# A change to a kernel

A Trainium2 kernel in Tile. Each change is traced through the code before it is run; then its result is given, and at the end why.

## The inputs

From the reference program:

~~~python
D_MODEL = 1024
BATCH = 1
SEQ = 1024
DEPTH = 1
D_MIX = 2 * D_MODEL
D_A = D_MIX // 2
D_B = D_MIX - D_A
A_GROUPS = 8
A_GROUP_DIM = D_A // A_GROUPS
A_CHUNK = 128
B_HEADS = 4
B_DK = D_B // 2 // B_HEADS
B_DV = D_B // B_HEADS
B_GATE_RANK = 16
B_GATE_TAU = 16.0
B_CHUNK = 64
D_IN = 3 * D_A + 2 * B_HEADS * B_DK + 2 * D_B + B_GATE_RANK
EPS = 1e-6
_first_inputs = first_inputs
_narrow_inputs = first_inputs
D_PLE = 256
M_HEADS = 4
M_HEAD_DIM = 128
M_WIDTH = M_HEADS * M_HEAD_DIM
M_CONV = 5
M_CHUNK = 64
N_GATE = 4 * M_HEADS
A_HEADS = 8
A_KV_HEADS = 2
A_HEAD_DIM = 64
A_WIDTH = A_HEADS * A_HEAD_DIM
A_KV_WIDTH = A_KV_HEADS * A_HEAD_DIM
A_GROUP = A_HEADS // A_KV_HEADS
WINDOW = 128
A_BLOCK = 128
MIX_WIDTH = M_WIDTH + A_WIDTH
IN_WIDTH = 4 * M_WIDTH + N_GATE + A_WIDTH + 2 * A_KV_WIDTH
D_FF = ((-(-8 * D_MODEL // 3) + 255) // 256) * 256
ALPHA = (2 * DEPTH) ** 0.25
BETA = (8 * DEPTH) ** -0.25
LN_EPS = 1e-5
MH_EPS = 1e-6
_first_inputs_2 = second_inputs
def setup_inputs(seed=0):
    out = dict(first_inputs(seed))
    for name, value in second_inputs(seed + 1).items():
        if name != "x":
            out[name + "_2"] = value
    for name, value in third_inputs(seed + 2).items():
        if name != "x":
            out[name + "_3"] = value
    return out
def setup_inputs(seed=0):
    import zlib
    import numpy as np
    out = dict(_drawn_inputs(seed))
    spreads = {}
    factors = {}
    for name, (base, spread) in spreads.items():
        noise = np.random.default_rng([zlib.crc32(name.encode()), seed]).standard_normal(out[name].shape)
        drawn = base * np.exp(spread * noise) if base else spread * noise
        out[name] = __import__('jax').numpy.asarray(drawn.astype(out[name].dtype))
    for name, factor in factors.items():
        out[name] = (out[name] * factor).astype(out[name].dtype)
    return out
~~~

## The kernel

This version passes the check below. Parts that the changes do not touch are left out, as marked.

~~~python
import math
from contextlib import ExitStack
import numpy as np
import concourse.bass as bass
import concourse.tile as tile
from concourse import mybir
from concourse.masks import make_identity
F32 = mybir.dt.float32
F32R = mybir.dt.float32r
U32 = mybir.dt.uint32
AF = mybir.ActivationFunctionType
ALU = mybir.AluOpType
AX = mybir.AxisListType
PSUM = bass.MemoryType.PSUM
DRAM = bass.MemoryType.DRAM
S = 1024
D = 1024
P = 128
NT = S // P
KT = D // P
KP = 2
NW = 6
PASS = 0.64
class Core:
    def __init__(self, ctx, tc):
        self.tc = tc
        self.nc = nc = tc.nc
        self.const = ctx.enter_context(tc.tile_pool(reuse_waits="tile", name="const", bufs=1))
        self.wpool = ctx.enter_context(tc.tile_pool(reuse_waits="tile", name="wpool", bufs=NW))
        self.rawpool = ctx.enter_context(tc.tile_pool(reuse_waits="tile", name="rawpool", bufs=2))
        self.tpool = ctx.enter_context(tc.tile_pool(reuse_waits="tile", name="tpool", bufs=4))
        self.ps_mm = ctx.enter_context(tc.tile_pool(name="ps_mm", bufs=2, space=PSUM))
        self.ps_tr = ctx.enter_context(tc.tile_pool(name="ps_tr", bufs=2, space=PSUM))
        self.ps_mx = ctx.enter_context(tc.tile_pool(name="ps_mx", bufs=3, space=PSUM))
        self.ps_pv = ctx.enter_context(tc.tile_pool(name="ps_pv", bufs=1, space=PSUM))
        self.dram = ctx.enter_context(tc.tile_pool(name="scratch", bufs=1, space=DRAM))
        self.idn = self.const.tile([P, P], F32, name="idn", tag="idn")
        make_identity(nc, self.idn)
        self.expo = self.const.tile([P, 64], F32, name="expo", tag="expo")
        nc.vector.memset(self.expo, -0.5)
        self.small = ctx.enter_context(tc.tile_pool(reuse_waits="tile", name="small", bufs=4))
    def rsqrt(self, ap, n, parts=P):
        self.nc.gpsimd.tensor_tensor(ap, ap, self.expo[:parts, :n], op=ALU.pow)
    def piece(self, src, n=512, kp=KP, scale=None, scale2=1.0):
        nc = self.nc
        w = self.wpool.tile([P, 2, kp, n], F32R, name="w", tag="w")
        raw = self.rawpool.tile([P, kp, n], F32, name="wraw", tag="wraw")
        nc.sync.dma_start(raw, src)
        if scale is None:
            nc.scalar.copy(w[:, 1], raw)
            nc.vector.tensor_sub(w[:, 0], raw, w[:, 1].bitcast(F32))
        else:
            for k in range(kp):
                nc.scalar.activation(w[:, 1, k], raw[:, k], AF.Copy, scale=scale[:, k:k + 1])
                nc.vector.scalar_tensor_tensor(
                    w[:, 0, k], raw[:, k], scale[:, k:k + 1], w[:, 1, k].bitcast(F32),
                    op0=ALU.mult, op1=ALU.subtract)
        return w
    def slab(self, src, k0=0, k1=KT, c0=0, n=512, kp=KP, scale=None):
        out = []
        for k in range(k0, k1, kp):
            w = self.piece(src[:, k:k + kp, c0:c0 + n], n, kp,
                           None if scale is None else scale[:, k - k0:k - k0 + kp])
            for j in range(kp):
                out.append((w[:, 1, j], w[:, 0, j]))
        return out
    def new_T(self, kt=KT):
        hi, lo = [], []
        for h in range(2):
            hi.append(self.tpool.tile([P, kt, 512], F32R, name="Thi", tag="T"))
            lo.append(self.tpool.tile([P, kt, 512], F32R, name="Tlo", tag="T"))
        return hi, lo
    def put_T(self, T, m, src, k0=0, kt=KT):
        nc = self.nc
        hi, lo = T[0][m // 4], T[1][m // 4]
        cs = slice((m % 4) * P, (m % 4) * P + P)
        for j in range(0, kt, 4):
            nk = min(4, kt - j)
# ... lines 79 to 98 stand in the diff
    def fm_steps(self, T, W, half, ps, c0, n, k0=0, every=3):
        nc = self.nc
        hi, lo = T[0][half], T[1][half]
        K = len(W)
        for k in range(K):
            wh, wl = W[k][0][:, c0:c0 + n], W[k][1][:, c0:c0 + n]
            nc.tensor.matmul(ps, wh, hi[:, k0 + k], start=k == 0, stop=False)
            nc.tensor.matmul(ps, wh, lo[:, k0 + k], start=False, stop=False)
            nc.tensor.matmul(ps, wl, hi[:, k0 + k], start=False, stop=k == K - 1)
            if k % every == every - 1 and k < K - 1:
                yield PASS * every, 0.0
    def fm(self, *a, **k):
        run(self.fm_steps(*a, **k))
    def mm_ps(self, parts=P, n=512):
        t = self.ps_mm.tile([P, 512], F32, name="mm", tag="mm")
        return t[:parts, :n]
    def mx_ps(self):
        return self.ps_mx.tile([P, 512], F32, name="mx", tag="mx")
    def bc_row(self, pool, src, n=D, tag=None, bufs=None):
        t = pool.tile([P, n], F32, name="bc", tag=tag, **({} if bufs is None else {"bufs": bufs}))
        self.nc.sync.dma_start(t, src.to_broadcast([P, n]))
        return t
    def ln_stats(self, src, n, st, scale=1.0, eps=1e-6):
# ... lines 122 to 124 left out
        for j in range(nb):
            nc.vector.bn_stats(bn[:, j], src[:, j * (n // nb):(j + 1) * (n // nb)])
        nc.vector.bn_aggr(st, bn)
        nc.vector.tensor_scalar(st[:, 1:2], st[:, 1:2], eps, scale, op0=ALU.add, op1=ALU.mult)
        self.rsqrt(st[:, 1:2], 1)
def run(gen):
    for _ in gen:
        pass
def chain(*gens):
    for g in gens:
        yield from g
def after(ready, gen):
    while not ready():
        yield 0.0, 2.0
    yield from gen
class Stream:
    def __init__(self, gen, total):
        self.gen, self.total, self.spent, self.ready, self.over = gen, total, 0.0, 0.0, False
    def step(self, t):
        r = next(self.gen, StopIteration)
        if r is StopIteration:
            self.over = True
            return t
        self.spent += r[0]
        self.ready = t + r[0] + r[1]
        return t + r[0]
def weave(*streams, back=()):
    goal = {id(s): (0.0, s.total) for s in streams}
    goal.update({id(s): (s.spent, max(share, 0.1)) for s, share in back})
    for s in [*streams, *(s for s, _ in back)]:
        s.ready = 0.0
    t = 0.0
    while any(not s.over for s in streams):
        live = [s for s in [*streams, *(s for s, _ in back)] if not s.over]
        ready = [s for s in live if s.ready <= t] or [min(live, key=lambda s: s.ready)]
        s = min(ready, key=lambda s: (s.spent - goal[id(s)][0]) / goal[id(s)][1])
        t = s.step(max(t, s.ready))
def block1(c, i, x1_out):
    nc, tc = c.nc, c.tc
    EPS = 1e-6
    cols, rows = i["cols"], i["rows"]
    with ExitStack() as ctx:
        pc = ctx.enter_context(tc.tile_pool(reuse_waits="tile", name="b1c", bufs=1))
        stage = ctx.enter_context(tc.tile_pool(reuse_waits="tile", name="b1s", bufs=2))
        a_scr = c.dram.tile([NT, P, D], F32, name="a_scr", tag="a_scr")
        b_scr = c.dram.tile([NT, P, D], F32, name="b_scr", tag="b_scr")
        sctx = ExitStack()
        ps_ = sctx.enter_context(tc.tile_pool(reuse_waits="tile", name="b1p", bufs=2))
        preb = c.bc_row(ps_, rows["pre"], tag="pre", bufs=1)
        T = c.new_T()
        for m in range(NT):
            xt = ps_.tile([P, D], F32, name="xt", tag="xt")
            nc.sync.dma_start(xt, i["x"][m])
            jk = ps_.tile([P, D], F32, name="xs", tag="xs")
            ss = c.small.tile([P, 1], F32, name="ss", tag="ss")
            nc.scalar.activation(jk, xt, AF.Square, accum_out=ss)
            nc.vector.tensor_scalar(ss, ss, 1.0 / D, EPS, op0=ALU.mult, op1=ALU.add)
# ... lines 182 to 195 left out
        W = c.slab(i["w_lr"], n=16, kp=8)
        for half in range(2):
# ... lines 198 to 200 left out
        with ExitStack() as actx:
            pa = actx.enter_context(tc.tile_pool(reuse_waits="tile", name="b1a", bufs=1))
# ... lines 203 to 207 left out
                pt = c.ps_tr.tile([P, 4, P], F32, name="pt", tag="tr")
# ... lines 209 to 214 left out
            for j in range(2):
                W = c.slab(i["w_av"][j])
# ... lines 217 to 225 left out
            for j in range(2):
                W = c.slab(i["w_au"][j])
# ... lines 228 to 242 left out
            for j in range(2):
                W = c.slab(i["w_ag"][j])
# ... lines 245 to 253 left out
        with ExitStack() as gctx:
            pg = gctx.enter_context(tc.tile_pool(reuse_waits="tile", name="b1g", bufs=2))
# ... lines 256 to 295 left out
            def project(h, e1, e2, al):
                W = c.slab(i["w_qkv"][h])
# ... lines 298 to 317 left out
            def attend(h, qe, ke, qa, v, al):
                nonlocal nsc
                o = pg.tile([P, NT, 256], F32, name="o", tag="o", bufs=1)
                ss = pg.tile([P, NT], F32, name="oss", tag="oss")
# ... lines 322 to 329 left out
                    kt = c.ps_tr.tile([P, 4, P], F32, name="pt", tag="tr")
# ... lines 331 to 362 left out
            def gate_out(h, o, ss):
                W = c.slab(i["w_bg"][h], n=256, kp=4)
# ... lines 365 to 380 left out
        with ExitStack() as octx:
            po_ = octx.enter_context(tc.tile_pool(reuse_waits="tile", name="b1o", bufs=1))
            acc = [po_.tile([P, D], F32, name=f"acc{m}", tag=f"acc{m}") for m in range(NT)]
            postb = c.bc_row(po_, rows["post"], tag="postb")
            for part, scr in enumerate((a_scr, b_scr)):
                T = c.new_T()
                for m in range(NT):
                    xt = po_.tile([P, D], F32, name="xt", tag="xt", bufs=2)
                    nc.sync.dma_start(xt, scr[m])
                    c.put_T(T, m, xt)
                for j in range(2):
                    W = c.slab(i["w_out"][j], k0=8 * part, k1=8 * part + 8, scale=bng if part else None)
# ... lines 393 to 401 left out
            for m in range(NT):
                xt = po_.tile([P, D], F32, name="xt", tag="xt", bufs=2)
                nc.sync.dma_start(xt, i["x"][m])
                jk = po_.tile([P, D], F32, name="xs", tag="xs", bufs=2)
                ss = c.small.tile([P, 1], F32, name="ss", tag="ss")
# ... lines 407 to 414 left out
ALPHA = 2.0 ** 0.25
# ... lines 416 to 423 left out
def mlstm(c, i, T, mix_scr):
    nc, tc = c.nc, c.tc
    cols = i["cols"]
    with ExitStack() as ctx:
        pc = ctx.enter_context(tc.tile_pool(reuse_waits="tile", name="m_c", bufs=1))
# ... lines 429 to 449 left out
        with ExitStack() as rctx:
            pr = rctx.enter_context(tc.tile_pool(reuse_waits="tile", name="m_r", bufs=1))
            W = c.slab(i["w2_gates"], n=P, kp=8)
# ... lines 453 to 508 left out
                pt = c.ps_tr.tile([P, NT, 36], F32, name="pt", tag="tr")
# ... lines 510 to 512 left out
        pg = ctx.enter_context(tc.tile_pool(reuse_waits="tile", name="m_g", bufs=1))
# ... lines 514 to 519 left out
        def project(h):
            W = c.slab(i["w2_head"][h])
# ... lines 522 to 545 left out
        def mix(h, q, k, v1, to):
# ... lines 547 to 590 left out
            C = None
            for n in range(NT):
# ... lines 593 to 597 left out
                pt = c.ps_tr.tile([P, 4, P], F32, name="pt", tag="tr")
# ... lines 599 to 602 left out
                C = step(0, n, C, w[0][:, n], kf)
            C = None
            for n in range(NT - 1, -1, -1):
                C = step(1, n, C, w[1][:, n], kb[:, n])
# ... lines 607 to 624 left out
def window_attention(c, i, T, mix_scr, qkv):
    nc, tc = c.nc, c.tc
    q, k, v = qkv
    with ExitStack() as ctx:
        pa = ctx.enter_context(tc.tile_pool(reuse_waits="tile", name="w_a", bufs=2))
# ... lines 630 to 644 left out
        for n in range(NT):
            b0, b1 = max(n - 1, 0), min(n + 2, NT)
            nk = (b1 - b0) * P
# ... lines 648 to 652 left out
            for h in range(8):
                lo = 64 * (h // 4)
# ... lines 655 to 662 left out
                pt = c.ps_tr.tile([P, 4, P], F32, name="pt", tag="tr")
# ... lines 664 to 678 left out
def block2(c, i, T, x1_scr, x3_scr):
    nc, tc = c.nc, c.tc
    cols, rows = i["cols"], i["rows"]
    mix_scr = c.dram.tile([NT, P, D], F32, name="mix_scr", tag="mix_scr")
    with ExitStack() as ctx:
        pq = ctx.enter_context(tc.tile_pool(reuse_waits="tile", name="w_q", bufs=1))
# ... lines 685 to 687 left out
        W = c.slab(i["w2_akv"], n=256, kp=4)
        for half in range(2):
# ... lines 690 to 696 left out
        W = c.slab(i["w2_aq"])
        q = [pq.tile([P, S], F32, name=f"aq{f}") for f in range(4)]
        for half in range(2):
# ... lines 700 to 704 left out
    with ExitStack() as ctx:
        po = ctx.enter_context(tc.tile_pool(reuse_waits="tile", name="b2o", bufs=1))
        acc = [po.tile([P, D], F32, name=f"acc{m}", tag=f"acc{m}") for m in range(NT)]
        T3 = c.new_T()
        T4 = c.new_T()
        with ExitStack() as wctx:
            stage = wctx.enter_context(tc.tile_pool(reuse_waits="tile", name="b2s", bufs=2))
            mng = stage.tile([P, 4], F32, name="mng", bufs=1)
            nc.sync.dma_start(mng, cols["mlstm_norm_g_2"])
            g1 = c.bc_row(stage, rows["ln1_g_2"], tag="g1", bufs=1)
            b1 = c.bc_row(stage, rows["ln1_b_2"], tag="b1", bufs=1)
            for m in range(NT):
                xt = stage.tile([P, D], F32, name="xt", tag="xt")
# ... lines 718 to 720 left out
            for j in range(2):
                W = c.slab(i["w2_out"][j], k0=0, k1=4, scale=mng) + c.slab(i["w2_out"][j], k0=4, k1=8)
                for m in range(NT):
                    ps = c.mm_ps()
                    c.tm(T3, W, m, ps, 0, 512)
                    a = acc[m][:, j * 512:(j + 1) * 512]
                    nc.vector.scalar_tensor_tensor(a, a, ALPHA, ps, op0=ALU.mult, op1=ALU.add)
            for m in range(NT):
                st = c.small.tile([P, 2], F32, name="st", tag="st")
                c.ln_stats(acc[m], D, st, eps=1e-5)
                ln_apply(c, acc[m], st, g1, b1)
                c.put_T(T4, m, acc[m])
        with ExitStack() as fctx:
            pf = fctx.enter_context(tc.tile_pool(reuse_waits="tile", name="b2f", bufs=2))
            def up(g):
                W = c.slab(i["w2_ffn_in"][g])
                hid = ([], [])
                for half in range(2):
                    hh = pf.tile([P, 2, 512], F32R, name="hh", tag=f"hh{half}")
                    hl = pf.tile([P, 2, 512], F32R, name="hl", tag=f"hl{half}")
                    for f in range(2):
                        pg = c.mm_ps()
# ... lines 743 to 745 left out
                        pu = c.mm_ps()
                        c.fm(T4, W, half, pu, 256 + f * P, P)
                        nc.vector.tensor_mul(sg, sg, pu)
                        nc.scalar.copy(hh[:, f], sg)
# ... lines 750 to 753 left out
            def down(g, hid):
                W = [c.slab(i["w2_ffn_out"][j], k0=2 * g, k1=2 * g + 2) for j in range(2)]
                for m in range(NT):
                    for j in range(2):
                        ps = c.mm_ps()
                        c.tm(hid, W[j], m, ps, 0, 512)
                        a = acc[m][:, j * 512:(j + 1) * 512]
                        if g == 0:
                            nc.vector.scalar_tensor_tensor(a, a, ALPHA, ps, op0=ALU.mult, op1=ALU.add)
# ... lines 763 to 769 left out
        with ExitStack() as lctx:
            pl = lctx.enter_context(tc.tile_pool(reuse_waits="tile", name="b2l", bufs=1))
            ph, plo = [], []
            for half in range(2):
# ... lines 774 to 777 left out
                nc.scalar.copy(h_, raw)
# ... lines 779 to 782 left out
            rb = {r: c.bc_row(pl, rows[r], tag=r) for r in ("ln2_g_2", "ln2_b_2", "ln_in_g_3", "ln_in_b_3")}
            for j in range(2):
                W = c.slab(i["w2_ple_gate"][j])
                Wp = c.slab(i["w2_ple_proj"][j], k0=0, k1=2)
                for m in range(NT):
                    ps = c.mm_ps()
                    c.tm(T4, W, m, ps, 0, 512)
                    tg = pl.tile([P, 512], F32, name="tg", tag="tg", bufs=2)
                    nc.scalar.activation(tg, ps, AF.Tanh, scale=0.5)
                    ps = c.mm_ps()
                    c.tm(PT, Wp, m, ps, 0, 512)
                    nc.vector.scalar_tensor_tensor(tg, tg, 1.0, ps, op0=ALU.add, op1=ALU.mult)
                    a = acc[m][:, j * 512:(j + 1) * 512]
                    nc.vector.scalar_tensor_tensor(a, tg, 0.5, a, op0=ALU.mult, op1=ALU.add)
            T5 = c.new_T()
            for m in range(NT):
                for g, b in (("ln2_g_2", "ln2_b_2"), ("ln_in_g_3", "ln_in_b_3")):
                    st = c.small.tile([P, 2], F32, name="st", tag="st")
                    c.ln_stats(acc[m], D, st, eps=1e-5)
                    ln_apply(c, acc[m], st, rb[g], rb[b])
                nc.sync.dma_start(x3_scr[m], acc[m])
                c.put_T(T5, m, acc[m])
# ... lines 805 to 810 stand in the diff
    names = ("gc", "ngc", "b", "nb", "be", "kd", "eg")
    out = {n: pc.tile([P, NT, 8], F32, name="c_" + n, tag="c_" + n) for n in names}
    R = 36
    with ExitStack() as ctx:
        pr = ctx.enter_context(tc.tile_pool(reuse_waits="tile", name="g_r", bufs=1))
        alog = pr.tile([P, 1], F32, name="alog")
        nc.sync.dma_start(alog, cols["a_log_3"])
        dtb = pr.tile([P, 1], F32, name="dtb")
        nc.sync.dma_start(dtb, cols["dt_bias_3"])
        nc.scalar.activation(alog, alog, AF.Exp)
        nc.vector.tensor_scalar_mul(alog, alog, -1.0)
        W = c.slab(i["w3_ab"], n=P, kp=8)
# ... lines 823 to 828 left out
        for half in range(2):
            ps = c.mm_ps()
# ... lines 831 to 838 left out
        nc.scalar.activation(t1, t1, AF.Exp, scale=-1.0)
        nc.scalar.activation(t1, t1, AF.Ln, bias=1.0)
        nc.vector.scalar_tensor_tensor(ga, ga, 0.0, t1, op0=ALU.max, op1=ALU.add)
# ... lines 842 to 845 left out
        nc.vector.tensor_tensor_scan(gc, rs, ga, 0.0, op0=ALU.mult, op1=ALU.add)
        nc.scalar.activation(gb, gb, AF.Tanh, scale=0.5)
        nc.vector.tensor_scalar(gb, gb, 1.0, 0.5, op0=ALU.add, op1=ALU.mult)
        gv = gc.rearrange("p (n c) -> p n c", c=64)
        nc.vector.tensor_sub(t1.rearrange("p (n c) -> p n c", c=64), gv[:, :, 63:64].to_broadcast([R, 16, 64]), gv)
# ... lines 851 to 862 left out
        nc.sync.dma_start(gl, l_scr.rearrange("a b -> (a b)")[None, :].to_broadcast([P, 8 * 16]))
        nc.sync.dma_start(g_scr[0:4], gc[0:4])
        for src, dst in ((gc, "gc"), (gb, "b"), (be, "be"), (rs, "eg"), (t1, "kd")):
            tt = pr.tile([R, S], F32, name="tt", tag="tt", bufs=2)
            nc.vector.tensor_copy(tt[0:32], src[0:32])
            nc.vector.tensor_copy(tt[32:36][:, ::-1], src[32:36])
            if dst == "gc":
                nc.sync.dma_start(g_scr[4:8], tt[32:36])
            pt = c.ps_tr.tile([P, NT, 36], F32, name="pt", tag="tr")
            for n in range(NT):
                nc.tensor.transpose(pt[:, n], tt[:, n * P:(n + 1) * P], c.idn[:R, :R])
            for d in range(2):
                ds_, ps_ = slice(4 * d, 4 * d + 4), slice(32 * d, 32 * d + 4)
                nc.vector.tensor_copy(out[dst][:, :, ds_], pt[:, :, ps_])
                if dst in ("gc", "b"):
                    nc.vector.tensor_scalar_mul(out["n" + dst][:, :, ds_], pt[:, :, ps_], -1.0)
    return out
class Gdn:
    def __init__(self, c, i, T, pc):
# ... lines 882 to 887 stand in the diff
        self.g_scr = c.dram.tile([8, S], F32, name="g_scr", tag="g_scr")
        self.l_scr = c.dram.tile([8, 16], F32, name="l_scr", tag="l_scr")
        self.rq = pc.tile([P, 4, NT], F32, name="rq")
        self.convw = pc.tile([P, 5, 12], F32, name="convw3")
        nc.sync.dma_start(self.convw, i["cols"]["conv_w_3"])
        self.ones = pc.tile([P, 1], F32, name="ones")
        nc.vector.memset(self.ones, 1.0)
        self.gl = pc.tile([P, 8, 16], F32, name="gl")
        self.cols = gdn_gates(c, i, T, pc, self.g_scr, self.l_scr, self.gl)
    def zslab(self, stage):
        c, nc = self.c, self.c.nc
        W = c.slab(self.i["w3_z"])
        for m in range(NT):
            ps = c.mm_ps()
            yield from c.tm_steps(self.T, W, m, ps, 0, 512)
            z = stage.tile([P, 512], F32, name="z", tag="nGr")
            nc.scalar.activation(z, ps, AF.Silu)
            nc.sync.dma_start(self.z_scr[m], z)
            yield 2 * PASS, 0.0
    def masks(self, pool):
# ... lines 908 to 918 left out
        for d in range(2):
            for h in range(4):
                nc.sync.dma_start(self.rec_d[d, h][:, :, 0:P].rearrange("m p n -> p m n"),
                                  zero[:, None, :].to_broadcast([P, NT, P]))
    def stage1(self, h, pool, raws):
        c, nc, T = self.c, self.c.nc, self.T
        W = c.slab(self.i["w3_qkv"][h], n=384)
        fmt = []
        for j in range(3):
            raw = raws[(3 * h + j) % len(raws)]
            for half in range(2):
                ps = c.mm_ps()
                yield from c.fm_steps(T, W, half, ps, j * P, P)
                nc.scalar.copy(raw[:, 2 + half * 512:514 + half * 512], ps)
                yield 2 * PASS, 0.0
            cv = pool.tile([P, S], F32, name="cv", tag=f"cv{j}")
            f = j * 4 + h
            nc.scalar.activation(cv, raw[:, 0:S], AF.Copy, scale=self.convw[:, 0, f:f + 1])
            for t in range(1, 5):
                nc.vector.scalar_tensor_tensor(cv, raw[:, t:t + S], self.convw[:, t, f:f + 1], cv,
                                               op0=ALU.mult, op1=ALU.add)
            nc.scalar.activation(cv, cv, AF.Silu)
            fmt.append(cv)
        self.projected.add(h)
# ... lines 943 to 946 left out
        pn = c.mx_ps()
        for j, t in enumerate((q, k)):
            for half in range(2):
                sq = pool.tile([P, 512], F32, name="sq", tag="z")
                nc.scalar.activation(sq, t[:, half * 512:half * 512 + 512], AF.Square)
                for m in range(4):
                    x = j * NT + half * 4 + m
                    nc.tensor.matmul(pn[:, x:x + 1], sq[:, m * P:(m + 1) * P], self.ones, start=True, stop=True)
        nc.vector.tensor_scalar_add(rr.rearrange("p a b -> p (a b)"), pn[:, :2 * NT], 1e-6)
        c.rsqrt(rr.rearrange("p a b -> p (a b)"), 2 * NT)
        nc.vector.tensor_scalar_mul(self.rq[:, h], rr[:, 0], P ** -0.5)
        cl = self.cols
        yield 0.3, 6.0
        def decays(m):
            gr = pool.tile([P, 2, 2 * P], F32, name="gr", tag="gr")
            ts = slice(m * P, (m + 2) * P)
            nc.sync.dma_start(gr, self.g_scr.rearrange("(d h) n -> h d n", d=2)[h, None, :, ts].to_broadcast([P, 2, 2 * P]))
            gm = pool.tile([P, 3, 2, P], F32, name="gm", tag="gm", bufs=2)
            gv = gr.rearrange("p d (x n) -> p d x n", n=P)
            for x in range(2):
                nc.gpsimd.tensor_add(gm[:, 0:2, x], gv[:, 0, None, x].to_broadcast([P, 2, P]), self.mAQ)
            nc.gpsimd.tensor_add(gm[:, 2], gv[:, 1], self.mB[:, None, :].to_broadcast([P, 2, P]))
# ... lines 969 to 975 left out
            pv = c.ps_tr.tile([P, 4, P], F32, name="pt", tag="tr")
# ... lines 977 to 981 left out
            pt = c.ps_tr.tile([P, 4, P], F32, name="pt", tag="tr")
# ... lines 983 to 988 left out
            pt = c.ps_tr.tile([P, 4, P], F32, name="pt", tag="tr")
# ... lines 990 to 1012 left out
    def invert(self, b, pool):
        c, nc = self.c, self.c.nc
        X = pool.tile([P, 32, 32], F32, name="iX", tag="iX")
        pr = pool.tile([P, 16 * 31], F32, name="ip", tag="ip")
        where = [(d, hh, k, ((d * 2 + hh) * 4 + k) * 8) for d in range(2) for hh in range(2) for k in range(4)]
        for d, hh, k, p0 in where:
            nc.sync.dma_start(X[p0:p0 + 8], self.rec_d[d, 2 * b + hh][:, 32 * k:32 * k + 32,
                                                                     P + 32 * k:P + 32 * k + 32])
        nc.gpsimd.affine_select(X, X, pattern=[[1, 32], [-1, 32]], compare_op=ALU.is_gt, fill=0.0, base=0,
                                channel_multiplier=0)
        nc.gpsimd.memset(X.rearrange("p a b -> p (a b)")[:, 0:1024:33], 1.0)
        for r in range(1, 32):
            row = pool.tile([P, 32], F32, name="irow", tag="irow", bufs=2)
            nc.vector.tensor_copy(row[:, 0:r], X[:, r, 0:r])
            for c0 in range(0, r, 16):
                n = min(16, r - c0)
                v = pr[:, :n * (r - c0)].rearrange("p (a b) -> p a b", a=n)
                nc.vector.tensor_mul(v, X[:, c0:r, c0:c0 + n].rearrange("p j c -> p c j"),
                                     row[:, None, c0:r].to_broadcast([P, n, r - c0]))
                nc.vector.tensor_reduce(X[:, r, c0:c0 + n], v, axis=AX.X, op=ALU.add)
            if r % 4 == 0:
                yield 0.0, 5.0
        for d, hh, k, p0 in where:
            nc.sync.dma_start(self.rec_d[d, 2 * b + hh][:, 32 * k:32 * k + 32, 32 * k:32 * k + 32], X[p0:p0 + 8])
        yield 0.0, 0.0
# ... lines 1038 to 1044 left out
    def scan(self, h, d, pool, O, seen, done):
# ... lines 1046 to 1058 left out
        def prep(m, rs_, xl):
# ... lines 1060 to 1064 left out
            yield 0.0
            pP = c.ps_tr.tile([P, 512], F32, name="pt", tag="tr")[:, :64]
            nc.tensor.matmul(pP, L, halves(XT, 32), start=True, stop=True)
            Pm = self.Pz[d, h % 2]
            for b in (slice(0, P),) if d else (slice(0, 32), slice(64, 96)):
                nc.scalar.copy(halves(Pm, 32)[b], pP[b].rearrange("p (a b) -> p a b", b=32))
            kd = L
            (nc.scalar.mul if d else nc.gpsimd.tensor_scalar_mul)(kd, k, cl["kd"][:, m, r:r + 1])
            nc.scalar.activation(k, k, AF.Copy, scale=cl["be"][:, m, r:r + 1])
            yield 0.11
            pZ = c.ps_tr.tile([P, 512], F32, name="pt", tag="tr")[:, :64]
# ... lines 1076 to 1082 left out
            yield 0.11
            pt = c.ps_tr.tile([P, 512], F32, name="pt", tag="tr")
            nc.tensor.matmul(pt[:, 0:P], F, v, start=True, stop=True)
            nc.tensor.matmul(pt[:, P:2 * P], k, F, start=True, stop=True)
            if d == 0:
                nc.scalar.copy(v, pt[:, 0:P])
            else:
                nc.scalar.activation(v, pt[:, 0:P], AF.Copy, scale=cl["b"][:, m, r:r + 1])
            nc.vector.tensor_copy(rs_[:, 0:384].rearrange("p (a b) -> p a b", b=192)[:, :, 0:64],
                                  pt[:, P:2 * P].rearrange("p (a b) -> p a b", b=64))
            yield 0.43
        nxt = load(0)
        O = O(h)
        yield 0.0, 3.0
        for cost in prep(*nxt):
            yield cost, 1.0
        for n in range(NT):
# ... lines 1100 to 1105 left out
            for x in range(2):
# ... lines 1107 to 1109 left out
                if St is None:
                    nc.gpsimd.memset(o, 0.0)
                else:
# ... lines 1113 to 1115 left out
                    nc.vector.scalar_tensor_tensor(u[me], ps[me, 0:P], s, u[me], op0=ALU.mult, op1=ALU.add)
                    e = cl["eg"][me, m, r:r + 1]
                    if (h, m, j) in seen:
                        nc.vector.scalar_tensor_tensor(o, ps[ot, 0:P], e, o, op0=ALU.mult, op1=ALU.add)
                    else:
                        nc.scalar.activation(o, ps[ot, 0:P], AF.Copy, scale=e)
                seen.add((h, m, j))
                yield 0.21 + next(more, 0.0), 1.2
# ... lines 1124 to 1128 left out
                if St is None:
                    nc.vector.tensor_copy(Sn, ps[:, 0:P])
                else:
                    nc.vector.scalar_tensor_tensor(Sn, St, self.gl[:, r, 2 * m + j:2 * m + j + 1], ps[:, 0:P],
                                                   op0=ALU.mult, op1=ALU.add)
                St = Sn
                if x:
                    nc.vector.tensor_add(O[:, m], O[:, m], ps[:, P:2 * P])
                yield 0.21 + 0.21 * x + next(more, 0.0), 1.2
        done(h)
    def scans(self, hs, pool, mix_scr):
        c, nc = self.c, self.c.nc
        O, seen, left = {}, set(), {h: 2 for h in hs}
        def out(h):
            if h not in O:
                O[h] = pool.tile([P, NT, P], F32, name="O", tag=f"O{h % 2}")
            return O[h]
        def done(h):
# ... lines 1147 to 1153 stand in the diff
                nc.scalar.activation(jk, o[:, m], AF.Square, accum_out=ss[:, m:m + 1])
            rq = self.rq[:, h]
            t = pool.tile([P, NT], F32, name="gt", tag="gt")
            nc.vector.tensor_mul(t, rq, rq)
            nc.vector.tensor_mul(ss, ss, t)
# ... lines 1159 to 1171 stand in the diff
        self.colm = pc.tile([P, 3, 32], F32, name="colm")
        nc.sync.dma_start(self.colm, i["k_colmask"])
    def vslab(self, pool):
        c, nc = self.c, self.c.nc
        W = c.slab(self.i["w3_nav"])
        for m in range(NT):
            if m % 4 == 0:
                v = pool.tile([P, 4, 512], F32, name="nvs", tag="nV")
            ps = c.mm_ps()
            yield from c.tm_steps(self.T, W, m, ps, 0, 512)
            nc.scalar.copy(v[:, m % 4], ps)
            if m % 4 == 3:
                nc.sync.dma_start(self.v_scr[(m - 3) * P:(m + 1) * P].rearrange("(x p) n -> p x n", p=P), v)
            yield 2 * PASS, 0.0
    def stream(self, p, pool, mix_scr):
        c, nc, T = self.c, self.c.nc, self.T
        W = c.slab(self.i["w3_naqk"][p], n=256, kp=4)
        q = pool.tile([P, S], F32, name="nq", tag="nq")
        k = pool.tile([P, S], F32, name="nk", tag="nk")
        for half in range(2):
            sl = slice(half * 512, half * 512 + 512)
            ps = c.mm_ps()
            yield from c.fm_steps(T, W, half, ps, 0, P)
            nc.scalar.mul(q[:, sl].rearrange("p (j r c) -> p r j c", j=4, r=8),
                          ps.rearrange("p (r j c) -> p r j c", r=8, j=4), 0.125)
            yield 2 * PASS, 0.0
            ps = c.mm_ps()
# ... lines 1199 to 1204 stand in the diff
            for j in range(4):
                nc.sync.dma_start(V[32 * r:32 * r + 32, :, j], vs[r, NA_SPAN[j]:NA_SPAN[j] + 32])
        o = pool.tile([P, 8, 2, 64], F32, name="no", tag="no")
        kr0, nr = (0, 4), (11, 12)
        def biases(e, half):
            t = pool.tile([P, 12, 48], F32, name="nGr", tag="nGr")
            n = nr[half]
            r0 = 4 if half == 0 else 0
            nc.sync.dma_start(t[:, :n], self.i["rpb_q"][2 * p + e][:, r0:r0 + n])
            nc.gpsimd.tensor_add(t[:, :n], t[:, :n], self.rowm[:, half, :n, None].to_broadcast([P, n, 48]))
            bb = []
            for kind, s0 in enumerate((16, 8, 0)):
                b = pool.tile([P, 12, 32], F32, name="nB", tag="nB", bufs=3)
                nc.gpsimd.tensor_add(b[:, :n], t[:, :n, s0:s0 + 32],
                                     self.colm[:, kind, None, :].to_broadcast([P, n, 32]))
# ... lines 1220 to 1222 left out
        def scores(i):
            e, half, j = i // 8, i // 4 % 2, i % 4
            lo, x = 64 * e, i % 8
# ... lines 1226 to 1231 left out
            nk = n * 32
            ps = c.mx_ps()
            qv = q[lo:lo + 64, x * P:(x + 1) * P]
            kv = k.rearrange("p (r c) -> p r c", c=64)[lo:lo + 64, kr0[half]:kr0[half] + n, NA_SPAN[j]:NA_SPAN[j] + 32]
            nc.tensor.matmul(ps[:, :nk], qv, kv, start=True, stop=True)
            s = pool.tile([P, 384], F32, name="ns", tag="ns", bufs=3)
            nc.vector.tensor_tensor_reduce(s[:, :nk], ps[:, :nk], st["B"][(0, 1, 1, 2)[j]], 1.0, -3e38,
                                           op0=ALU.add, op1=ALU.max, accum_out=mx[:, x:x + 1])
            nc.vector.tensor_scalar_mul(nm[:, x:x + 1], mx[:, x:x + 1], -1.0)
            nc.scalar.activation(s[:, :nk], s[:, :nk], AF.Exp, bias=nm[:, x:x + 1], accum_out=sm[:, x:x + 1])
            return s, nk
        def turn(s, nk):
            pt = c.ps_tr.tile([P, 4, P], F32, name="pt", tag="tr")
            pT = pool.tile([P, 3, P], F32, name="npT", tag="npT", bufs=2)
            for g in range(3):
                w = min(P, nk - g * P)
                nc.tensor.transpose(pt[:w, g], s[:, g * P:g * P + w], c.idn)
            if nk == 384:
                nc.scalar.copy(pT, pt[:, 0:3])
            else:
                nc.scalar.copy(pT[:, 0:2], pt[:, 0:2])
                nc.scalar.copy(pT[:96, 2], pt[:96, 2])
            return pT, nk
        def weigh(i, pT, nk):
            e, half, j, x = i // 8, i // 4 % 2, i % 4, i % 8
            lo = 64 * e
# ... lines 1258 to 1260 left out
            for g in range(3):
                w = min(P, nk - g * P)
                nc.tensor.matmul(pv[:, x * 64:(x + 1) * 64], pT[:w, g],
                                 V[:w, kr0[half] // 4 + g, j, lo:lo + 64], start=g == 0, stop=g == 2)
# ... lines 1265 to 1268 left out
            nc.scalar.copy(oe, pv.rearrange("p (a b) -> p a b", b=64))
            nc.vector.reciprocal(sm, sm)
            sq = pool.tile([P, 64], F32, name="nsq", tag="nsq")
            ss = pool.tile([P, 8], F32, name="nss", tag="nss")
            for y in range(8):
                nc.scalar.activation(sq, oe[:, y], AF.Square, accum_out=ss[:, y:y + 1])
            nc.vector.tensor_mul(ss, ss, sm)
            nc.vector.tensor_mul(ss, ss, sm)
            nc.vector.tensor_scalar(ss, ss, 1.0 / 64, 1e-6, op0=ALU.mult, op1=ALU.add)
            c.rsqrt(ss, 8)
            nc.vector.tensor_mul(ss, ss, sm)
            nc.vector.tensor_mul(oe, oe, ss[:, :, None].to_broadcast([P, 8, 64]))
        A, B = None, None
        for i in range(18):
            if B is not None:
                weigh(i - 2, *B)
# ... lines 1285 to 1291 stand in the diff
                                  o[:, half * 4 + j].rearrange("p a b -> p (a b)"))
def block3(c, i, T, x3_scr, out):
# ... lines 1294 to 1301 stand in the diff
            return stack.enter_context(tc.tile_pool(reuse_waits="tile", name=name, bufs=1, side=side))
        pi = pool(ctx, "gi", "left")
        pn = pool(ctx, "na", "left")
        with ExitStack() as gctx:
            p1 = pool(gctx, "g1", "right")
            gdn.masks(p1)
            raws = []
            for r in range(2):
                t = p1.tile([P, S + 4], F32, name=f"raw{r}", tag=f"raw{r}")
                nc.gpsimd.memset(t[:, 0:2], 0.0)
                nc.gpsimd.memset(t[:, S + 2:S + 4], 0.0)
                raws.append(t)
            g = gdn.stage1(0, p1, raws)
            for _ in range(18):
                next(g)
            weave(Stream(g, 6), Stream(na.vslab(pn), 41))
            staged = set()
            def stages():
# ... lines 1320 to 1359 stand in the diff
                c.put_T(T4, m, acc[m])
        pf = ctx.enter_context(tc.tile_pool(reuse_waits="tile", name="b3f", bufs=2))
        b1c = pf.tile([P, 32], F32, name="b1c", bufs=1)
        nc.sync.dma_start(b1c, cols["b1_3"])
        def up(g):
            W = c.slab(i["w3_1"][g], n=256, kp=4)
            hid = ([], [])
            for half in range(2):
                hh = pf.tile([P, 2, 512], F32R, name="hh", tag=f"hh{half}")
                hl = pf.tile([P, 2, 512], F32R, name="hl", tag=f"hl{half}")
                for f in range(2):
                    ps = c.mm_ps()
# ... lines 1372 to 1376 left out
                    nc.scalar.copy(hh[:, f], r)
# ... lines 1378 to 1381 left out
        b2b = c.bc_row(pf, rows["b2_3"], tag="b2b", bufs=1)
        g2 = c.bc_row(pf, rows["ln2_g_3"], tag="g2", bufs=1)
        l2 = c.bc_row(pf, rows["ln2_b_3"], tag="l2", bufs=1)
        def down(g, hid):
            W = [c.slab(i["w3_2"][j], k0=2 * g, k1=2 * g + 2) for j in range(2)]
            for m in range(NT):
                if g == 1:
                    nc.gpsimd.tensor_add(acc[m], acc[m], b2b)
                for j in range(2):
                    ps = c.mm_ps()
                    c.tm(hid, W[j], m, ps, 0, 512)
                    a = acc[m][:, j * 512:(j + 1) * 512]
                    if g == 0:
                        nc.vector.scalar_tensor_tensor(a, a, ALPHA, ps, op0=ALU.mult, op1=ALU.add)
                    else:
                        nc.vector.tensor_add(a, a, ps)
                if g == NFF3 - 1:
                    st = c.small.tile([P, 2], F32, name="st", tag="st")
                    c.ln_stats(acc[m], D, st, eps=1e-5)
                    ln_apply(c, acc[m], st, g2, l2)
                    nc.sync.dma_start(out[m], acc[m])
# ... lines 1403 to 1407 left out
def _pack(w, n):
    K, C = w.shape
    return w.reshape(K // P, P, C // n, n).transpose(2, 1, 0, 3)
# ... lines 1411 to 1421 left out
    for half in range(2):
# ... lines 1423 to 1430 left out
def _layout(a):
    cat = np.concatenate
    o = {}
    o["x"] = a["x"].reshape(NT, P, D)
# ... lines 1435 to 1494 left out
def layers(tc, ins, out):
# ... lines 1496 to 1498 left out
    with ExitStack() as ctx:
        c = Core(ctx, tc)
        x1 = c.dram.tile([NT, P, D], F32, name="x1_scr", tag="x1_scr")
        x3 = c.dram.tile([NT, P, D], F32, name="x3_scr", tag="x3_scr")
        T = block1(c, i, x1)
        T = block2(c, i, T, x1, x3)
# ... lines 1505 to 1517 left out
~~~

## The check

Each version is built for the chip and then run in the instruction-level simulator with its race detector on. The run must end, and the outputs must be finite and agree with the reference within bounds. A version can fail by a data race, a semaphore race, a deadlock, NaN or inf, wrong values, a read of memory that it has not written, or a refusal by the build. The simulator fills memory that was never written with NaN and refuses most reads of bytes that still belong to an earlier tile. Tile gives a tile its slot at its first write; tiles of one tag take their slots in the order in which the code first writes them, while other ready work may be reordered; a deadlock over slots is found when the kernel is built.

## Change 1, to the kernel above

~~~diff
--- before.py
+++ after.py
@@ -79,20 +79,22 @@
             pt = self.ps_tr.tile([P, 4, P], F32, name="pt", tag="tr")
             for k in range(nk):
                 nc.tensor.transpose(pt[:, k], src[:, (j + k) * P:(j + k + 1) * P], self.idn)
-            h = hi[:, k0 + j:k0 + j + nk, cs]
-            nc.scalar.copy(h, pt[:, :nk])
-            nc.vector.tensor_sub(lo[:, k0 + j:k0 + j + nk, cs], pt[:, :nk], h.bitcast(F32))
-    def tm_steps(self, T, W, m, ps, c0, n, k0=0, start=True, stop=True, every=3):
+            self.part(hi[:, k0 + j:k0 + j + nk, cs], lo[:, k0 + j:k0 + j + nk, cs], pt[:, :nk])
+    def part(self, hi, lo, src):
+        self.nc.scalar.copy(hi, src)
+        self.nc.vector.tensor_sub(lo, src, hi.bitcast(F32))
+    def tm_steps(self, T, W, m, ps, c0, n, ks=None, start=True, stop=True, every=3):
         nc = self.nc
         hi, lo = T[0][m // 4], T[1][m // 4]
         cs = slice((m % 4) * P, (m % 4) * P + P)
         K = len(W)
-        for k in range(K):
-            wh, wl = W[k][0][:, c0:c0 + n], W[k][1][:, c0:c0 + n]
-            nc.tensor.matmul(ps, hi[:, k0 + k, cs], wh, start=start and k == 0, stop=False)
-            nc.tensor.matmul(ps, hi[:, k0 + k, cs], wl, start=False, stop=False)
-            nc.tensor.matmul(ps, lo[:, k0 + k, cs], wh, start=False, stop=stop and k == K - 1)
-            if k % every == every - 1 and k < K - 1:
+        for x in range(K):
+            k = x if ks is None else ks[x]
+            wh, wl = W[x][0][:, c0:c0 + n], W[x][1][:, c0:c0 + n]
+            nc.tensor.matmul(ps, hi[:, k, cs], wh, start=start and x == 0, stop=False)
+            nc.tensor.matmul(ps, hi[:, k, cs], wl, start=False, stop=False)
+            nc.tensor.matmul(ps, lo[:, k, cs], wh, start=False, stop=stop and x == K - 1)
+            if x % every == every - 1 and x < K - 1:
                 yield PASS * every * max(n, 256) / 512, 0.0
     def tm(self, *a, **k):
         run(self.tm_steps(*a, **k))
@@ -805,6 +807,7 @@
     return T5
 NFF3 = 16
 NA_SPAN = (0, 8, 24, 32)
+EARLY = (0, 1, 4, 5, 6)
 def gdn_gates(c, i, T, pc, g_scr, l_scr, gl):
     nc, tc = c.nc, c.tc
     cols = i["cols"]
@@ -882,6 +885,7 @@
         self.c, self.i, self.T = c, i, T
         nc = c.nc
         self.projected = set()
+        self.done = {}
         self.rec_s = c.dram.tile([4, NT, P, 3 * P], F32, name="rec_s", tag="rec_s")
         self.rec_d = c.dram.tile([2, 4, NT, P, 3 * P], F32, name="rec_d", tag="rec_d")
         self.z_scr = c.dram.tile([NT, P, 512], F32, name="z_scr", tag="z_scr")
@@ -1147,7 +1151,10 @@
             left[h] -= 1
             if left[h]:
                 return
+            run(self.zgen)
             o = O[h]
+            z = self.zpool.tile([P, NT, P], F32, name="zt", tag="iX")
+            nc.sync.dma_start(z, self.z_scr[:, :, h * P:(h + 1) * P].rearrange("m p n -> p m n"))
             ss = pool.tile([P, NT], F32, name="gss", tag="gss")
             jk = pool.tile([P, P], F32, name="gjk", tag="XT", bufs=4)
             for m in range(NT):
@@ -1159,13 +1166,17 @@
             nc.vector.tensor_scalar(ss, ss, 1.0 / P, 1e-6, op0=ALU.mult, op1=ALU.add)
             c.rsqrt(ss, NT)
             nc.vector.tensor_mul(ss, ss, rq)
-            nc.vector.tensor_mul(o, o, ss[:, :, None].to_broadcast([P, NT, P]))
-            nc.sync.dma_start(mix_scr[:, :, h * P:(h + 1) * P].rearrange("m p n -> p m n"), o)
+            for m in range(NT):
+                nc.vector.scalar_tensor_tensor(o[:, m], o[:, m], ss[:, m:m + 1], z[:, m], op0=ALU.mult, op1=ALU.mult)
+            self.done[h] = o
+            if h < 2:
+                nc.sync.dma_start(mix_scr[:, :, h * P:(h + 1) * P].rearrange("m p n -> p m n"), o)
         return [(self.scan(h, d, pool, out, seen, done), 13.6) for h in hs for d in range(2)]
 class Na:
     def __init__(self, c, i, T, pc):
         self.c, self.i, self.T = c, i, T
         nc = c.nc
+        self.projected, self.done = set(), {}
         self.v_scr = c.dram.tile([S, 512], F32, name="v_scr", tag="v_scr")
         self.rowm = pc.tile([P, 2, 12], F32, name="rowm")
         nc.sync.dma_start(self.rowm, i["k_rowmask"])
@@ -1199,6 +1210,7 @@
             yield from c.fm_steps(T, W, half, ps, P, P)
             nc.scalar.copy(k[:, sl], ps)
             yield 2 * PASS, 1.0
+        self.projected.add(p)
         V = pool.tile([P, 4, 4, P], F32, name="nV", tag="nV")
         vs = self.v_scr[:, p * P:(p + 1) * P].rearrange("(g r c) n -> r c g n", c=64, r=4)
         for r in range(4):
@@ -1285,7 +1297,8 @@
             B = turn(*A) if A is not None else None
             A = scores(i) if i < 16 else None
             yield 1.28, 2.3
-        for half in range(2):
+        self.done[p] = o
+        for half in range(2 if p < 3 else 0):
             for j in range(4):
                 dst = mix_scr.rearrange("m p n -> (m p) n").rearrange("(a c) n -> a c n", c=64)
                 nc.sync.dma_start(dst[8 * half:8 * half + 8, 16 * j:16 * j + 16, 512 + p * P:512 + (p + 1) * P],
@@ -1294,8 +1307,11 @@
     nc, tc = c.nc, c.tc
     cols, rows = i["cols"], i["rows"]
     mix_scr = c.dram.tile([NT, P, D], F32, name="mix3", tag="mix3")
+    y_scr = c.dram.tile([NT, P, D], F32, name="y3", tag="y3")
     with ExitStack() as ctx:
         pc = ctx.enter_context(tc.tile_pool(reuse_waits="tile", name="b3c", bufs=1))
+        ng = pc.tile([P, 8], F32, name="ng")
+        nc.sync.dma_start(ng, cols["mixnorm_3"])
         gdn = Gdn(c, i, T, pc)
         na = Na(c, i, T, pc)
         def pool(stack, name, side):
@@ -1320,40 +1336,72 @@
                 for h in (1, 2, 3):
                     yield from gdn.stage1(h, p1, raws)
                     staged.add(h)
-            near = Stream(chain(*(na.stream(p, pn, mix_scr) for p in range(4))), 170)
-            weave(Stream(stages(), 110), Stream(after(lambda: 1 in staged, gdn.invert(0, pi)), 1), back=[(near, 85)])
+            weave(Stream(stages(), 110), Stream(after(lambda: 1 in staged, gdn.invert(0, pi)), 1),
+                  Stream(chain(*(na.stream(p, pn, mix_scr) for p in (0, 1))), 85))
         p3 = pool(ctx, "g3", "right")
         gdn.consts3(p3)
+        gdn.zpool = pi
+        gdn.zgen = gdn.zslab(pn)
         scans = zip(gdn.scans((0, 1), p3, mix_scr), gdn.scans((2, 3), p3, mix_scr))
-        gate = Stream(gdn.zslab(pn), 41)
-        weave(*[Stream(chain(x, y), n + k) for (x, n), (y, k) in scans], Stream(gdn.invert(1, pi), 1), near, gate)
+        def out_early():
+            for m in range(NT):
+                xt = pi.tile([P, 640], F32, name="xt", tag="iX")
+                nc.sync.dma_start(xt[:, 0:256], mix_scr[m][:, 0:256])
+                nc.sync.dma_start(xt[:, 256:], mix_scr[m][:, 512:896])
+                c.put_T(T3, m, xt, 0, 2)
+                c.put_T(T3, m, xt[:, 256:], 4, 3)
+                yield 0.6, 0.5
+            for j in range(2):
+                W = [w for a, b in ((0, 2), (4, 6), (6, 7))
+                     for w in c.slab(i["w3_out"][j], k0=a, k1=b, kp=b - a, scale=ng[:, a:b])]
+                for m in range(NT):
+                    y = pi.tile([P, 512], F32, name="y", tag=("iX", "ip")[m % 2])
+                    nc.sync.dma_start(y, x3_scr[m][:, j * 512:(j + 1) * 512])
+                    ps = c.mm_ps()
+                    yield from c.tm_steps(T3, W, m, ps, 0, 512, ks=EARLY)
+                    nc.vector.scalar_tensor_tensor(y, y, ALPHA, ps, op0=ALU.mult, op1=ALU.add)
+                    nc.sync.dma_start(y_scr[m][:, j * 512:(j + 1) * 512], y)
+                    yield 2 * PASS, 0.0
+        T3 = None
+        def out_gated():
+            nonlocal T3
+            while 3 not in na.projected or not {0, 1} <= gdn.done.keys() or 2 not in na.done:
+                yield 0.0, 2.0
+            T3 = c.new_T()
+            yield from out_early()
+        weave(*[Stream(chain(x, y), n + k) for (x, n), (y, k) in scans], Stream(gdn.invert(1, pi), 1),
+              Stream(gdn.zgen, 100),
+              Stream(chain(*(na.stream(p, pn, mix_scr) for p in (2, 3))), 85), Stream(out_gated(), 56))
+        for h in (2, 3):
+            for half in range(2):
+                pt = c.ps_tr.tile([P, 4, P], F32, name="pt", tag="tr")
+                for x in range(4):
+                    nc.tensor.transpose(pt[:, x], gdn.done[h][:, 4 * half + x], c.idn)
+                c.part(T3[0][half][:, h], T3[1][half][:, h], pt.rearrange("p a b -> p (a b)"))
+        for half in range(2):
+            pt = c.ps_tr.tile([P, 4, 8, 16], F32, name="pt", tag="tr")
+            for j in range(4):
+                nc.tensor.transpose(pt[:, j].rearrange("p a b -> p (a b)"),
+                                    na.done[3][:, half * 4 + j].rearrange("p a b -> p (a b)"), c.idn)
+            hi, lo = (t[half][:, 7].rearrange("p (r j c) -> p j r c", j=4, c=16) for t in T3)
+            c.part(hi, lo, pt)
     with ExitStack() as ctx:
         po = ctx.enter_context(tc.tile_pool(reuse_waits="tile", name="b3o", bufs=1))
         acc = [po.tile([P, D], F32, name=f"acc{m}", tag=f"acc{m}") for m in range(NT)]
-        T3 = c.new_T()
         T4 = c.new_T()
         with ExitStack() as wctx:
-            stage = wctx.enter_context(tc.tile_pool(reuse_waits="tile", name="b3s", bufs=2))
-            ng = stage.tile([P, 8], F32, name="ng", bufs=1)
-            nc.sync.dma_start(ng, cols["mixnorm_3"])
-            g1 = c.bc_row(stage, rows["ln1_g_3"], tag="g1", bufs=1)
-            b1 = c.bc_row(stage, rows["ln1_b_3"], tag="b1", bufs=1)
+            stage = wctx.enter_context(tc.tile_pool(reuse_waits="tile", name="b3s", bufs=1))
+            g1 = c.bc_row(stage, rows["ln1_g_3"], tag="g1")
+            b1 = c.bc_row(stage, rows["ln1_b_3"], tag="b1")
+            W = [[w for a, b in ((2, 4), (7, 8))
+                  for w in c.slab(i["w3_out"][j], k0=a, k1=b, kp=b - a, scale=ng[:, a:b])] for j in range(2)]
             for m in range(NT):
-                xt = stage.tile([P, D], F32, name="xt", tag="xt")
-                nc.sync.dma_start(xt, mix_scr[m])
-                z = stage.tile([P, 512], F32, name="zt", tag="zt")
-                nc.sync.dma_start(z, gdn.z_scr[m])
-                nc.vector.tensor_mul(xt[:, :512], xt[:, :512], z)
-                c.put_T(T3, m, xt)
-                nc.sync.dma_start(acc[m], x3_scr[m])
-            for j in range(2):
-                W = c.slab(i["w3_out"][j], scale=ng)
-                for m in range(NT):
+                nc.sync.dma_start(acc[m], y_scr[m])
+                for j in range(2):
                     ps = c.mm_ps()
-                    c.tm(T3, W, m, ps, 0, 512)
+                    c.tm(T3, W[j], m, ps, 0, 512, ks=(2, 3, 7))
                     a = acc[m][:, j * 512:(j + 1) * 512]
-                    nc.vector.scalar_tensor_tensor(a, a, ALPHA, ps, op0=ALU.mult, op1=ALU.add)
-            for m in range(NT):
+                    nc.vector.tensor_add(a, a, ps)
                 st = c.small.tile([P, 2], F32, name="st", tag="st")
                 c.ln_stats(acc[m], D, st, eps=1e-5)
                 ln_apply(c, acc[m], st, g1, b1)
~~~

### Trace

1. The hunks in order.
- `put_T`/`part`: the hi/lo split moves into a helper.
- `tm_steps`: `k0` is replaced by the index list `ks`.
- `EARLY = (0, 1, 4, 5, 6)` is new.
- `Gdn`/`Na`: `done` and `projected` records are added.
- `scans.done`: it drains `zgen`, loads `z` in `pi` tag `iX`, gates `o`, and writes `mix_scr` only for h < 2.
- `stream`: it records `projected` and `done`, and does not store p = 3.
- `block3` head: `y_scr` is new and `ng` is placed in `pc`.
- `block3` weaves: streams p = 0, 1 go in the first, p = 2, 3 and `out_gated` in the second.
- Tail of the first context: direct transposes of heads 2, 3 and p = 3 into `T3`.
- Second context: `y_scr` is loaded, and three k-tiles per half are multiplied with weights scaled by `ng`.

2. `tm_steps` with `ks=None` gives k = x, the old order with `k0=0`. Printed callers pass no `k0`; calls in left-out lines cannot be read. With `EARLY`, x = 0 reads T tile 0, x = 2 reads tile 4 and x = 4 reads tile 6 and stops. The early weights come from (0,2), (4,6), (6,7), five tuples in that order. With (6,7), `kp=1` and the scale slice is `ng[:, 6:7]`, of width 1. The tail list (2,4), (7,8) gives three tuples for `ks=(2, 3, 7)`. The indices agree, and the two partial products cover k = 0..7 once.

3. Does `out_early` read `mix_scr` before it is written? It reads columns 0..255 and 512..895. Heads 0 and 1 record `self.done[h] = o` and store in the same call. Stream 2 records `done` and stores without a yield between. Streams 0 and 1 ended in the earlier weave. The gate `not {0, 1} <= gdn.done.keys() or 2 not in na.done` therefore places every store earlier in the code. `xt` is fully filled: 256 columns plus 384. `put_T(..., 4, 3)` reads exactly those 384.

4. Slots of `w`: are six enough? `zgen` holds 8/2 = 4 pieces and a running na stream holds 8/4 = 2, which is 6. `out_early` starts only after `run(self.zgen)` and after 3 is in `na.projected`, so it finds those pieces past their last use and takes 3. The tail takes 2 × 2 = 4. Closed by the gate.

5. Slots of `T`: four, all held by the incoming `T`. Its last users are `zgen` and the na projections, and the gate puts both before `T3`'s first write; `stage1` ended in the earlier weave. In the tail `put_T(T4, 0, acc[0])` is coded before `T3` is used for m = 1. `T4`'s hi0 must wait for m = 3's matmuls. Those need `W`, `acc[1..3]`, `y_scr` and `ps_mm`, none of which depends on `T4`. They are ready work that may be ordered ahead, and likewise half 1 waits for m = 7. No dependency cycle appears.

6. Slots of `iX`: `invert(1)` keeps `X` across yields, and `done(0)` may request `z`. `invert` has a total of 1 and zero cost, so it is stepped whenever ready; seven waits of 5.0 end near 35. Four scans at about 13.6 put the end of heads 0/1 later. Even if they crossed, `X`'s remaining work does not need `z`. Later, `y` keeps `iX` or `ip` through the yields in `tm_steps` while `done(2)` asks for `z`. `y` needs only `T3`, `W` and `ps_mm`, so it finishes first. No cycle here either. `ip` grows from 496 to 512 floats, 64 bytes.

7. `ps_mm` has two slots. In the second weave `zgen` and the na projection hold at most one each; `out_early` begins when both are finished. Running `zgen` from `done` starts no generator that is already executing, since that one is suspended; its `Stream` later meets StopIteration and is marked over.

8. The direct transposes. `gdn.done[2]` and `[3]` sit in tags `O0` and `O1` of `p3`, still open. `pt[:, x]` receives 128 tokens, so four of them make the 512 of a half, written to k = 2 or 3. For p = 3 the removed store put partition 16r + c at token 64r + 16j + c. The view `p (r j c) -> p j r c` with j = 4, c = 16 does the same, at k = 7. `part` has one PSUM input and one SBUF input on VectorE. The Trainium skill's PSUM page allows at most one tensor input from PSUM, so this is legal. The patterns have three free dims.

9. The gating order: `o * ss * z`, then weights scaled by `ng`, equals the old product. `z_scr` is complete in code order because of `run(self.zgen)`. `y = ALPHA * x3 + early`, and the tail adds the rest with `tensor_add`, so ALPHA is applied once.

10. Who owns `ng` at each read? It is made by `ng = pc.tile([P, 8], F32, name="ng")`, and `pc = ctx.enter_context(...name="b3c"...)` belongs to the first `with ExitStack() as ctx:`. The reads in `out_early` lie inside that block. The tail begins a second `with ExitStack() as ctx:`, at the indent of the first, so the first stack has exited and `b3c` is closed. After that, `po` and `stage` are opened over released space. The tail then runs `c.slab(i["w3_out"][j], k0=a, k1=b, kp=b - a, scale=ng[:, a:b])`.

11. Is `ng` kept alive or remade? The removed `ng = stage.tile([P, 8], F32, name="ng", bufs=1)` and its DMA were the second block's own copy, and nothing replaces them. `piece` reads `scale[:, k:k + 1]` in both the ScalarE activation and the VectorE operation, so the closed tile is read for (2,4) and (7,8) in both j. `T3` does not share the fault, since it lives in `tpool`, opened in `Core`.

12. Could the reads still be harmless? A tile's release depends on its accessors, and the overlapping `acc` writes come later in code than the slabs. If late accessors are counted, the old bytes survive and the values are right. The printed lines do not show whether a closed pool admits such a read. What they show is a read of bytes whose pool has been given back.

13. Weighing. Indices, gates, slots and the token map close in steps 2 to 9. The remaining fault is the tail's use of `ng` after `b3c` closes, met on every schedule. The likeliest first report is a refused read of memory no longer owned by that tile. A refusal by the build itself is the near alternative, and a harmless late release is the way it could still pass.

Verdict before the run: it reads memory that it has not written, or goes out of bounds (chance of passing: 36 in 100).

### Result

The version passed the check.

## Why change 1 passed

A near version produced NaN or inf:

~~~text
NonfiniteError: z_scr_17111 has 32768 nan elements, 25%
~~~

From that version to this one:

~~~diff
--- before.py
+++ after.py
@@ -1152,4 +1152,5 @@
             if left[h]:
                 return
+            run(self.zgen)
             o = O[h]
             z = self.zpool.tile([P, NT, P], F32, name="zt", tag="iX")
@@ -1341,4 +1342,5 @@
         gdn.consts3(p3)
         gdn.zpool = pi
+        gdn.zgen = gdn.zslab(pn)
         scans = zip(gdn.scans((0, 1), p3, mix_scr), gdn.scans((2, 3), p3, mix_scr))
         def out_early():
@@ -1369,5 +1371,5 @@
             yield from out_early()
         weave(*[Stream(chain(x, y), n + k) for (x, n), (y, k) in scans], Stream(gdn.invert(1, pi), 1),
-              Stream(gdn.zslab(pn), 41),
+              Stream(gdn.zgen, 100),
               Stream(chain(*(na.stream(p, pn, mix_scr) for p in (2, 3))), 85), Stream(out_gated(), 56))
         for h in (2, 3):
~~~

The easiest place to break is `done`, which loads `self.z_scr[:, :, h * P:(h + 1) * P]` as soon as both scans of a head end, when another stream, `zslab`, may still be producing `z_scr`. Generator stepping fixes code order, and dependencies follow it. A DMA emitted before the writing one therefore has no write to wait for. `run(self.zgen)` ahead of the load emits every remaining `nc.sync.dma_start(self.z_scr[m], z)` first.

The near version lacked that drain and left the order to `weave`. Its message fits: one head's load covers 8 × 128 × 128 = 131072 elements, and 32768 is 25% of that, two tiles of 128 × 128. So two of the eight `m` tiles were unwritten when the load ran, likely `m` = 6 and 7 at the first `done`; the message names neither. The handle `gdn.zgen = gdn.zslab(pn)` lets `done` and the `Stream` share one generator. Raising 41 to 100 only shifts the weave's pace and guarantees nothing.

The deciding rule, a load must be emitted after the stores it needs, comes from the code, with the message showing the simulator's NaN fill.

The late `ng` read passed too. Likely its release waits for all its accessors; no run isolates this.

On a chip. No chip run of this version is shown, and a pass in the simulator leaves that open.

The trace in hindsight. Steps 10, 11 and 13 went wrong. They took the exit of `ctx`, which closes the pool of `ng = pc.tile([P, 8], F32, name="ng")`, as giving the bytes away at once. A tile's release depends on all its accessors, and the printed tail emits both `scale=ng[:, a:b]` slabs before `nc.sync.dma_start(acc[m], y_scr[m])`. Step 12 set this out and step 13 overrode it with a fault "met on every schedule" and a refusal as its likeliest report, which no rule supported. Step 12 also asserted that `acc` overlaps `ng`, though no printed line gives the addresses; `g1` and `b1`, written before the slabs, went unmentioned. The passing version does have the late read, and it proved harmless in the simulator.

Step 9 found the line that matters, but gave it one sentence. It did not ask what `weave` alone would order, which the two independent streams in the printed call would have answered.

To carry over. When a change makes one woven generator read a DRAM scratch that another generator fills, check that the stores the load needs are emitted in code order before it, for example by a drain or a gate; stream totals alone do not guarantee that. A tile used after its pool closes is not by itself a fault, as this pass shows: ask whether that last access depends on something that reuses its bytes.
